# Retention per-head RMS statistics for heads 0 to 2 moved to a block-transpose, partial-sum and small-matmul path

A Trainium2 kernel in raw Bass, reviewed for correctness before it was run.

## The reference

~~~python
import jax, jax.numpy as jnp
from jax import lax
import numpy as np
D_MODEL = 1024
BATCH = 1
SEQ = 512
DEPTH = 2
CHUNK = 64
N_MIXERS = 2
EPS = 1e-6
A_HEADS = 16
A_HEAD_DIM = 64
A_KV_HEADS = 2
A_GROUP = A_HEADS // A_KV_HEADS
A_WINDOW = 128
A_WINDOW_CHUNKS = A_WINDOW // CHUNK
ROPE_THETA = 500000.0
ROPE_DIM = A_HEAD_DIM // 4
A_Q_COLS = A_HEADS * A_HEAD_DIM
A_KV_COLS = A_KV_HEADS * A_HEAD_DIM
A_IN_COLS = A_Q_COLS + 2 * A_KV_COLS
R_HEADS = 4
R_QK_DIM = D_MODEL // R_HEADS
R_V_DIM = 2 * D_MODEL // R_HEADS
R_ROT_BASE = 10000.0
R_QK_COLS = R_HEADS * R_QK_DIM
R_V_COLS = R_HEADS * R_V_DIM
R_IN_COLS = 2 * R_QK_COLS + 2 * R_V_COLS
D_FF = 2816
CONV_WIDTH = 3
N_A_LAYERS = (DEPTH + 1) // 2
N_B_LAYERS = DEPTH // 2
kernel_name = "hybrid_swa_sink_retention_convffn"
def rmsnorm(x, g):
    xf = x.astype(jnp.float32)
    y = xf * lax.rsqrt(jnp.mean(xf * xf, axis=-1, keepdims=True) + EPS)
    return (y * g.astype(jnp.float32)).astype(x.dtype)
def rotary(x, pos, base, rot_dim):
    half = rot_dim // 2
    inv_freq = base ** (-jnp.arange(half, dtype=jnp.float32) * 2.0 / rot_dim)
    ang = pos[:, None] * inv_freq[None, :]
    cos = jnp.cos(ang)[:, None, :].astype(x.dtype)
    sin = jnp.sin(ang)[:, None, :].astype(x.dtype)
    x1 = x[..., :half]
    x2 = x[..., half:rot_dim]
    return jnp.concatenate([x1 * cos - x2 * sin, x2 * cos + x1 * sin, x[..., rot_dim:]], axis=-1)
def swa_sink_attention(h, w_qkv, w_o, q_gain, k_gain, sinks):
    B, S, _ = h.shape
    nc = S // CHUNK
    qkv = h @ w_qkv
    q, k, v = jnp.split(qkv, [A_Q_COLS, A_Q_COLS + A_KV_COLS], axis=-1)
    q = q.reshape(B, S, A_HEADS, A_HEAD_DIM)
    k = k.reshape(B, S, A_KV_HEADS, A_HEAD_DIM)
    v = v.reshape(B, S, A_KV_HEADS, A_HEAD_DIM)
    q = rmsnorm(q, q_gain)
    k = rmsnorm(k, k_gain)
    pos = jnp.arange(S, dtype=jnp.float32)
    q = rotary(q, pos, ROPE_THETA, ROPE_DIM)
    k = rotary(k, pos, ROPE_THETA, ROPE_DIM)
    qb = q.reshape(B, nc, CHUNK, A_KV_HEADS, A_GROUP, A_HEAD_DIM)
    pad = A_WINDOW_CHUNKS - 1
    kp = jnp.pad(k.reshape(B, nc, CHUNK, A_KV_HEADS, A_HEAD_DIM), ((0, 0), (pad, 0), (0, 0), (0, 0), (0, 0)))
    vp = jnp.pad(v.reshape(B, nc, CHUNK, A_KV_HEADS, A_HEAD_DIM), ((0, 0), (pad, 0), (0, 0), (0, 0), (0, 0)))
    kb = jnp.concatenate([kp[:, j:j + nc] for j in range(A_WINDOW_CHUNKS)], axis=2)
    vb = jnp.concatenate([vp[:, j:j + nc] for j in range(A_WINDOW_CHUNKS)], axis=2)
    src_chunk = jnp.arange(nc)[:, None] - pad + jnp.arange(A_WINDOW_CHUNKS)[None, :]
    valid = jnp.repeat(src_chunk >= 0, CHUNK, axis=1)
    scores = jnp.einsum('bnqhgd,bnkhd->bnhgqk', qb, kb, preferred_element_type=jnp.float32)
    scores = scores * (A_HEAD_DIM ** -0.5)
    scores = jnp.where(valid[None, :, None, None, None, :], scores, jnp.float32(-1e30))
    sink = sinks.astype(jnp.float32).reshape(A_KV_HEADS, A_GROUP)[None, None, :, :, None, None]
    m = jnp.maximum(jnp.max(scores, axis=-1, keepdims=True), sink)
    p = jnp.exp(scores - m)
    probs = p / (jnp.sum(p, axis=-1, keepdims=True) + jnp.exp(sink - m))
    out = jnp.einsum('bnhgqk,bnkhd->bnqhgd', probs.astype(v.dtype), vb)
    return out.reshape(B, S, A_Q_COLS) @ w_o
def retention(h, w_in, w_o):
    B, S, _ = h.shape
    nc = S // CHUNK
    q, k, v, g = jnp.split(h @ w_in, [R_QK_COLS, 2 * R_QK_COLS, 2 * R_QK_COLS + R_V_COLS], axis=-1)
    q = q.reshape(B, S, R_HEADS, R_QK_DIM)
    k = k.reshape(B, S, R_HEADS, R_QK_DIM)
    v = v.reshape(B, S, R_HEADS, R_V_DIM)
    pos = jnp.arange(S, dtype=jnp.float32)
    q = rotary(q, pos, R_ROT_BASE, R_QK_DIM)
    k = rotary(k, pos, R_ROT_BASE, R_QK_DIM) * jnp.asarray(R_QK_DIM ** -0.5, dtype=k.dtype)
    dt = q.dtype
    log_gamma = jnp.log1p(-jnp.power(2.0, -5.0 - jnp.arange(R_HEADS, dtype=jnp.float32)))
    idx = jnp.arange(CHUNK, dtype=jnp.float32)
    intra = jnp.exp(log_gamma[:, None, None] * jnp.abs(idx[:, None] - idx[None, :])).astype(dt)
    q_dec = jnp.exp(log_gamma[:, None] * (idx + 1.0)).astype(dt)[None, :, :, None]
    k_dec = jnp.exp(log_gamma[:, None] * (CHUNK - 1.0 - idx)).astype(dt)[None, :, :, None]
    chunk_dec = jnp.exp(log_gamma * CHUNK).astype(dt)[None, :, None, None]
    def to_chunks(t):
        return t.reshape(B, nc, CHUNK, R_HEADS, t.shape[-1]).transpose(1, 0, 3, 2, 4)
    def step(state, inp):
        qi, ki, vi = inp
        s = jnp.einsum('bhqd,bhkd->bhqk', qi, ki) * intra
        o = jnp.einsum('bhqk,bhkv->bhqv', s, vi) + jnp.einsum('bhqd,bhdv->bhqv', qi, state) * q_dec
        state = state * chunk_dec + jnp.einsum('bhkd,bhkv->bhdv', ki * k_dec, vi)
        return state, o
    state0 = jnp.zeros((B, R_HEADS, R_QK_DIM, R_V_DIM), dt)
    _, o = lax.scan(step, state0, (to_chunks(q), to_chunks(k), to_chunks(v)))
    o = o.transpose(1, 0, 3, 2, 4).reshape(B, S, R_HEADS, R_V_DIM)
    of = o.astype(jnp.float32)
    o = (of * lax.rsqrt(jnp.mean(of * of, axis=-1, keepdims=True) + EPS)).astype(dt)
    return (jax.nn.silu(g) * o.reshape(B, S, R_V_COLS)) @ w_o
def conv_ffn(h, w_up, conv_w, conv_b, w_down):
    u = h @ w_up
    u = lax.conv_general_dilated(u, conv_w, window_strides=(1,), padding=[(CONV_WIDTH - 1, 0)],
                                 dimension_numbers=('NWC', 'WIO', 'NWC'),
                                 feature_group_count=2 * D_FF) + conv_b
    a, b = jnp.split(u, 2, axis=-1)
    return (jax.nn.gelu(a, approximate=False) * b) @ w_down
def setup_inputs(seed: int = 0) -> dict:
    key = jax.random.key(seed)
    ks = jax.random.split(key, 14)
    f32 = jnp.float32
    def w(k, shape, fan_in):
        return jax.random.normal(k, shape, f32) * (fan_in ** -0.5)
    return {
        "x": jax.random.normal(ks[0], (BATCH, SEQ, D_MODEL), f32),
        "norm1_g": 1.0 + 0.02 * jax.random.normal(ks[1], (DEPTH, D_MODEL), f32),
        "norm2_g": 1.0 + 0.02 * jax.random.normal(ks[2], (DEPTH, D_MODEL), f32),
        "attn_w_qkv": w(ks[3], (N_A_LAYERS, D_MODEL, A_IN_COLS), D_MODEL),
        "attn_w_o": w(ks[4], (N_A_LAYERS, A_Q_COLS, D_MODEL), A_Q_COLS),
        "attn_q_gain": 1.0 + 0.02 * jax.random.normal(ks[5], (N_A_LAYERS, A_HEAD_DIM), f32),
        "attn_k_gain": 1.0 + 0.02 * jax.random.normal(ks[6], (N_A_LAYERS, A_HEAD_DIM), f32),
        "attn_sinks": 0.5 * jax.random.normal(ks[7], (N_A_LAYERS, A_HEADS), f32),
        "ret_w_in": w(ks[8], (N_B_LAYERS, D_MODEL, R_IN_COLS), D_MODEL),
        "ret_w_o": w(ks[9], (N_B_LAYERS, R_V_COLS, D_MODEL), R_V_COLS),
        "ffn_w_up": w(ks[10], (DEPTH, D_MODEL, 2 * D_FF), D_MODEL),
        "ffn_conv_w": w(ks[11], (DEPTH, CONV_WIDTH, 1, 2 * D_FF), CONV_WIDTH),
        "ffn_conv_b": 0.01 * jax.random.normal(ks[12], (DEPTH, 2 * D_FF), f32),
        "ffn_w_down": w(ks[13], (DEPTH, D_FF, D_MODEL), D_FF),
    }
def reference(x, norm1_g, norm2_g, attn_w_qkv, attn_w_o, attn_q_gain, attn_k_gain, attn_sinks,
              ret_w_in, ret_w_o, ffn_w_up, ffn_conv_w, ffn_conv_b, ffn_w_down):
    for i in range(DEPTH):
        j = i // N_MIXERS
        h = rmsnorm(x, norm1_g[i])
        if i % N_MIXERS == 0:
            x = x + swa_sink_attention(h, attn_w_qkv[j], attn_w_o[j], attn_q_gain[j], attn_k_gain[j], attn_sinks[j])
        else:
            x = x + retention(h, ret_w_in[j], ret_w_o[j])
        h = rmsnorm(x, norm2_g[i])
        x = x + conv_ffn(h, ffn_w_up[i], ffn_conv_w[i], ffn_conv_b[i], ffn_w_down[i])
    return x
_drawn_inputs = setup_inputs
def setup_inputs(seed=0):
    import zlib
    import numpy as np
    out = dict(_drawn_inputs(seed))
    spreads = {}
    factors = {'attn_q_gain': 8.0,
     'attn_k_gain': 8.0,
     'attn_sinks': 8.0,
     'ffn_conv_b': 4.667,
     'norm2_g': 2.923}
    for name, (base, spread) in spreads.items():
        noise = np.random.default_rng([zlib.crc32(name.encode()), seed]).standard_normal(out[name].shape)
        drawn = base * np.exp(spread * noise) if base else spread * noise
        out[name] = __import__('jax').numpy.asarray(drawn.astype(out[name].dtype))
    for name, factor in factors.items():
        out[name] = (out[name] * factor).astype(out[name].dtype)
    return out
~~~

## The kernel before

This version passed the check below.

Parts that the change does not touch are left out, as marked.

~~~python
from contextlib import ExitStack
import numpy as np
import concourse.bass as bass
from concourse import mybir
F32 = mybir.dt.float32
F32R = mybir.dt.float32r
ALU = mybir.AluOpType
ACT = mybir.ActivationFunctionType
AX = mybir.AxisListType
P = 128
D = 1024
S = 512
KT = D // P
PT = S // P
EPS = 1e-6
CHUNK = 64
NCH = S // CHUNK
A_DH, A_KVH = 64, 2
A_ROT = A_DH // 4
A_SCALE = A_DH ** -0.5
ROPE_THETA = 500000.0
R_HEADS = 4
R_QK = D // R_HEADS
R_V = 2 * D // R_HEADS
R_BASE = 10000.0
RV_T = R_V // P
D_FF = 2816
FT = D_FF // P
KH = FT // 2
UW = 2048
DW = KH * P
KVC = 256
KV_ACT = 3
WARM_COLS = 256
WARM_MMS = 6
PAIR_KV = 0
PAIR_Q = 1
PAIR_WO = 3
PAIR_UP = (5, 40)
PAIR_DN = (5 + FT // 2, 40 + FT // 2)
PAIR_RET = PAIR_DN[0] + KT
assert PAIR_RET == 24 and PAIR_RET + 4 * R_HEADS == PAIR_UP[1]
C_DMAS = 6
NORM_A, NORM_F0, NORM_R, NORM_F1 = range(4)
SQ_BASE = (0, KT, 2 * KT, 3 * KT + R_HEADS * RV_T)
SQ_HEAD = 3 * KT
XE_WH, XE_WO, XE_DN0 = 0, KT, 2 * KT
XE_RO = 3 * KT
XE_DN1 = 3 * KT + R_HEADS * KT
TD_QKV = 0
TD_WO = 9
TD_UP0 = TD_WO + 12
TD_RO = TD_UP0 + FT
TD_UP1 = TD_RO + 6 * R_HEADS
ST_A, ST_F0, ST_R, ST_HEAD, ST_F1 = 0, 1, 2, 3, 3 + R_HEADS
ROW_F0, ROW_R, ROW_HEAD, ROW_F1 = 0, 1, 2, 1 + R_HEADS
def trunk(nc, xT, w_kv, w_q, w_ao, w_up0, w_dn0, w_ret, w_up1, w_dn1, gains, conv, gain_col, gain_rot, sinks,
          ident_d, rot_a, rot_r, decay, root_mem, out):
    ctx = ExitStack()
    with ctx:
        def sb(name, shape, dt=F32, scope=ctx):
            return scope.enter_context(nc.sbuf_tensor(name, shape, dt))
        def sem(name):
            return ctx.enter_context(nc.semaphore(name))
        x = sb("x", [P, KT, S])
# ... lines 66 to 72 left out
        ident = sb("ident", [P, P])
        ones = sb("ones", [P, 1])
        warm = sb("warm", [P, 1])
        mhalf = sb("mhalf", [P, 32])
        sq = sb("sq", [P, 2, S])
        ssum = sb("ssum", [P, S])
        var = sb("var", [P, 2, PT])
        rcol = sb("rcol", [P, 2, PT])
        rbc = sb("rbc", [P, 2, S])
        root = sb("root", [PT, P])
        ps = ctx.enter_context(nc.psum_tensor("ps", [P, 8, S], F32))
        att = ExitStack()
        qn = sb("qn", [P, PT, D], scope=att)
        qT = sb("qT", [P, NCH, KT, CHUNK], scope=att)
        a_hi = sb("a_hi", [P, KT, S], F32R, scope=att)
        a_lo = sb("a_lo", [P, KT, S], F32R, scope=att)
        kTo = sb("kTo", [P, A_KVH, PT, P], scope=att)
        kTe = sb("kTe", [P, A_KVH, PT, P], scope=att)
        kd = sb("kd", [P, PT, A_KVH, 2, A_DH], scope=att)
# ... lines 92 to 153 left out
        kv_in = [sem(f"kv_in{k}") for k in range(KT)]
        kv_hi_ok, kv_lo_ok = sem("kv_hi_ok"), sem("kv_lo_ok")
        cst = sem("cst")
        w_loaded = [sem("w_loaded0"), sem("w_loaded1")]
        w_hi_ok, w_lo_ok, w_used = sem("w_hi_ok"), sem("w_lo_ok"), sem("w_used")
        tile_done = sem("tile_done")
        h_hi_ok, h_ready = sem("h_hi_ok"), sem("h_ready")
        sq_ok, ssum_ok = sem("sq_ok"), sem("ssum_ok")
        col_done, var_ok, r_ok, bc_done, bc_ok = (sem(n) for n in ("col_done", "var_ok", "r_ok", "bc_done", "bc_ok"))
        row_done, row_ok, row_out, row_in = (sem(n) for n in ("row_done", "row_ok", "row_out", "row_in"))
        xe_ok = sem("xe_ok")
        v_ok, ve_ok = sem("v_ok"), sem("ve_ok")
        evar_ok = sem("evar_ok")
        ksq_ok, kss_ok, kvar_ok, ks_ok, kn_ok, krot_ok = (sem(n) for n in (
            "ksq_ok", "kss_ok", "kvar_ok", "ks_ok", "kn_ok", "krot_ok"))
        qsq_ok, qss_ok, qvar_ok, qs_ok, qn_ok, qrot_ok = (sem(n) for n in (
            "qsq_ok", "qss_ok", "qvar_ok", "qs_ok", "qn_ok", "qrot_ok"))
        pool_step = sem("pool_step")
        kt_done, kt_ok, qt_done, qt_ok = (sem(n) for n in ("kt_done", "kt_ok", "qt_done", "qt_ok"))
# ... lines 173 to 189 left out
        def q_sums(eng, n):
            if n % PT < PT - 1:
                eng.wait_ge(tile_done, TD_QKV + 3 * (n // PT + 1) + n % PT + 1)
            else:
                eng.wait_ge(w_used, 2 * (n // PT + 2))
        def w_sums(eng, h, m):
            if m % 4 < 3:
                eng.wait_ge(tile_done, TD_WO + 3 * (2 * h + m // 4) + m % 4 + 1)
            else:
                eng.wait_ge(w_used, 2 * (PAIR_WO + h) + m // 4 + 1)
        def w_bank(h, m):
            return m % 4 if h else 6 + m % 2
        def score_bank(g, par):
            return 2 * (g % 2) + par
        KT_BANK, TT_BANK, PV_BANK = 2, 4, 5
        GROUPS = [(g // NCH, g % NCH) for g in range(A_KVH * NCH)]
        def kv_cols(k):
            return 1, slice(k * KVC, (k + 1) * KVC)
        def kv_load(eng, k):
            if k < KT:
                s, cols = kv_cols(k)
                landed = w_loaded[1] if k == KT - 1 else kv_in[k]
                eng.dma_start(raw[:, s, cols], w_kv[:, cols]).then_inc(landed, 16)
        def kv_wait(eng, part, unit_done, k):
            if k % 4 == 3:
                eng.wait_ge(unit_done, k // 4 + 1)
            else:
                eng.wait_ge(part, k - k // 4 + 1)
        @block.sync
        def _(sp):
            def load(src, pair, s, cols):
                sp.wait_ge(w_lo_ok, 2 * pair + s - 1)
                sp.dma_start(raw[:, s, 0:cols], src).then_inc(w_loaded[s], 16)
            for k in range(KT):
                sp.dma_start(x[:, k, :], xT[k]).then_inc(x_in[k], 16)
                if k == 0:
                    kv_load(sp, 0)
                if k + 1 >= KV_ACT:
                    kv_load(sp, k + 1)
            sp.dma_start(raw[:, 0, 0:UW // 2], w_q[0][:, 0:UW // 2]).then_inc(q_in, 16)
            sp.dma_start(raw[:, 0, UW // 2:UW], w_q[0][:, UW // 2:UW]).then_inc(w_loaded[0], 16 * (PAIR_Q + 1))
            load(w_q[1], PAIR_Q, 1, UW)
            for s in range(2):
                load(w_q[2 + s], PAIR_Q + 1, s, UW)
            for j in range(2):
                for s in range(2):
                    load(w_ao[2 * j + s], PAIR_WO + j, s, UW)
            def rows(src, i):
                return src[bass.ds(i, 1), :, :].rearrange("o p f -> (o p) f")
            def spread(row, which):
                sp.wait_ge(row_ok, row + 1)
                sp.dma_start(root_mem, root[:, :]).then_inc(row_out, 16)
                sp.wait_ge(row_out, 16 * row + 16)
                sp.dma_start(rbc[:, which, :],
                             root_mem.rearrange("t p -> (t p)").unsqueeze(0).to_broadcast([P, S])).then_inc(row_in, 16)
            def mlp(layer, w_up, w_dn):
                for j in range(2):
                    for s in range(2):
                        load(w_up[2 * j + s], PAIR_UP[layer] + j, s, UW)
                spread(ROW_F1 if layer else ROW_F0, 0)
                with sp.Fori(2, FT // 2) as j:
# ... lines 251 to 259 left out
            spread(ROW_R, 0)
            for j in range(2, 4):
                for s in range(2):
                    load(w_ret[2 * j + s], PAIR_RET + j, s, UW)
            with sp.Fori(0, R_HEADS - 1) as h:
                for i in range(4):
                    for s in range(2):
                        load(rows(w_ret, 8 * h + 2 * (4 + i) + s), PAIR_RET + 4 * h + 4 + i, s, UW)
                        if i == 0 and s == 0:
                            spread(ROW_HEAD + h, 1)
            mlp(1, w_up1, w_dn1)
            for m in range(KT - 1):
                sp.wait_ge(xe_ok, XE_DN1 + m + 1)
                sp.dma_start(out[m], x[:, m, :]).then_inc(o_out, 16)
            sp.wait_ge(xe_ok, XE_DN1 + KT)
            sp.dma_start(out[KT - 1][:, 0:S // 2], x[:, KT - 1, 0:S // 2]).then_inc(o_out, 16)
            sp.wait_ge(o_out, 16 * (KT + 1))
        @block.scalar
        def _(act):
# ... lines 279 to 281 left out
            def split(pair, s, cols):
                act.wait_ge(w_loaded[s], 16 * (pair + 1))
                act.wait_ge(w_used, 2 * pair + s - 1)
                nc.scalar.activation(w_hi[:, s, 0:cols], raw[:, s, 0:cols], ACT.Copy).then_inc(w_hi_ok, 1)
            def hi_part(norm, m):
                nc.scalar.activation(h_hi[:, m, :], x[:, m, :], ACT.Copy,
# ... lines 288 to 290 left out
                square(SQ_BASE[norm], m, x[:, m, :])
            def square(base, m, src):
                n = base + m
                if not (isinstance(n, int) and n < 2):
                    act.wait_ge(ssum_ok, n - 1)
                nc.scalar.activation(sq[:, m % 2, :], src, ACT.Square).then_inc(sq_ok, 1)
            def broadcast_out(which, bank):
                act.wait_ge(bc_done, 1)
                nc.scalar.activation(rbc[:, which, :], ps[:, bank, :], ACT.Copy).then_inc(bc_ok, 1)
            def root_out(row, bank=7):
                act.wait_ge(row_done, row + 1)
                nc.scalar.activation(root[:, :], ps[0:PT, bank, 0:P], ACT.Copy).then_inc(row_ok, 1)
            act.wait_ge(warm_ok, 1)
            nc.scalar.activation(warm[:, :], warm[:, :], ACT.Copy)
            act.wait_ge(g_in, 16)
            for k in range(KT):
                s, cols = kv_cols(k)
                if k == 0:
                    act.wait_ge(x_in[k], 16)
                    hi_part(NORM_A, k)
                act.wait_ge(w_loaded[1] if k == KT - 1 else kv_in[k], 16)
                nc.scalar.activation(w_hi[:, s, cols], raw[:, s, cols],
                                     ACT.Copy).then_inc(w_hi_ok if k % 4 == 3 else kv_hi_ok, 1)
                if k > 0:
                    act.wait_ge(x_in[k], 16)
                    hi_part(NORM_A, k)
            act.wait_ge(q_in, 16)
            nc.scalar.activation(w_hi[:, 0, 0:UW // 2], raw[:, 0, 0:UW // 2], ACT.Copy).then_inc(q_hi_half, 1)
            act.wait_ge(w_loaded[0], 16 * (PAIR_Q + 1))
            nc.scalar.activation(w_hi[:, 0, UW // 2:UW], raw[:, 0, UW // 2:UW], ACT.Copy).then_inc(w_hi_ok, 1)
            def x_square(k):
                nc.scalar.activation(xsq[:, k, :], x[:, k, :], ACT.Square).then_inc(sq_ok, 1)
            def key_square(t):
                if t < PT - 1:
                    act.wait_ge(tile_done, TD_QKV + t + 1)
                else:
                    act.wait_ge(w_used, 2)
                nc.scalar.activation(sqq[:, 0, t * P:(t + 1) * P], ps[:, t, 0:P], ACT.Square).then_inc(ksq_ok, 1)
            def values_in(t):
                if t == 0:
                    act.wait_ge(r_ok, ST_A + 1)
                    act.wait_ge(kn_ok, 1)
                nc.scalar.activation(va[:, t, :], ps[:, t, P:2 * P], ACT.Copy,
# ... lines 334 to 486 left out
            def qkvg(h, first, final=False):
# ... lines 488 to 496 left out
                split(pv + 1, 0, UW)
                act.wait_ge(w_used, 2 * pv + 2)
                for t in range(PT):
                    nc.scalar.activation(v_hi[:, t, :], ps[:, 4 + t, :], ACT.Copy,
                                         scale=rcol[:, 0, t:t + 1]).then_inc(vhi_ok, 1)
                split(pv + 1, 1, UW)
                for t in range(PT):
                    w = S - t * P
                    act.wait_ge(pf_ok, 4 * h + t + 1)
                    nc.scalar.activation(p_hi[:, t, 0:w], pf[:, t % 2, 0:w], ACT.Copy).then_inc(phi_ok, 1)
                for m in range(2):
                    gate(h, m)
# ... lines 509 to 513 left out
                if final:
                    broadcast_out(1, bank=5)
                    for m in range(2):
                        out_hi(h, m)
                    gate(h, 3)
                    for m in range(2, RV_T):
                        out_hi(h, m)
                    split(pv + 2, 1, UW)
                else:
                    root_out(ROW_HEAD + h, bank=5)
                    split(pv + 2, 1, UW)
                    gate(h, 3)
                    for m in range(RV_T):
                        out_hi(h, m)
            def gate(h, m):
                act.wait_ge(gx_ok, 4 * h + m + 1)
                nc.scalar.activation(sg[:, m, :], sg[:, m, :], ACT.Silu).then_inc(sg_ok, 1)
            def out_hi(h, m):
                act.wait_ge(ot_ok, 4 * h + m + 1)
                nc.scalar.activation(o_hi[:, m, :], sg[:, m, :], ACT.Copy).then_inc(ohi_ok, 1)
            def rotated(h, s):
                for i in range(2):
                    act.wait_ge(rot_ok, 4 * h + 2 * s + i + 1)
                    nc.scalar.activation(qk_hi[:, 2 * s + i, :], rt[:, 2 * i, :], ACT.Copy).then_inc(qhi_ok, 1)
            act.wait_ge(w_used, 2 * PAIR_RET)
            act.dma_start(tab, rot_r).then_inc(r_in, 16)
            act.dma_start(dec[:, :, :], decay).then_inc(r_in, 16)
# ... lines 541 to 545 left out
            for m in range(KT):
                act.wait_ge(xe_ok, XE_RO + KT * (R_HEADS - 1) + m + 1)
                hi_part(NORM_F1, m)
                square(SQ_BASE[NORM_F1], m, x[:, m, :])
# ... lines 550 to 556 left out
        def _(dve):
# ... lines 558 to 562 left out
                dve.wait_ge(h_hi_ok, KT * norm + m + 1)
                nc.vector.scalar_tensor_tensor(lm, xm, g, hm.bitcast(F32), ALU.mult,
                                               ALU.subtract).then_inc(h_ready, 1)
            def lo_static(norm, m):
                lo_tile(norm, m, x[:, m, :], h_hi[:, m, :], h_lo[:, m, :], gain[:, norm, m:m + 1])
            def variance(n, which, width, bank=6):
                dve.wait_ge(col_done, n + 1)
                nc.vector.tensor_scalar(var[:, which, :], ps[:, bank, 0:PT], 1.0 / width, EPS, ALU.mult,
                                        ALU.add).then_inc(var_ok, 1)
            def add_tile(m, bank):
                nc.vector.tensor_tensor(x[:, m, :], ps[:, bank, :], x[:, m, :], ALU.add).then_inc(xe_ok, 1)
            nc.vector.memset(warm[:, :], 0.0).then_inc(warm_ok, 1)
            nc.vector.memset(sq[:, 0, 0:WARM_COLS], 0.0).then_inc(zero_ok, 1)
            for k in range(KT):
                s, cols = kv_cols(k)
                if k == 0:
                    lo_static(NORM_A, k)
                kv_wait(dve, kv_hi_ok, w_hi_ok, k)
                nc.vector.tensor_tensor(w_lo[:, s, cols], raw[:, s, cols], w_hi[:, s, cols].bitcast(F32),
# ... lines 582 to 590 left out
            def x_add(m):
                dve.wait_ge(sq_ok, SQ_BASE[NORM_A] + m + 1)
                if m == 1:
                    nc.vector.tensor_tensor(ssum[:, :], xsq[:, 0, :], xsq[:, 1, :], ALU.add).then_inc(ssum_ok, 2)
                else:
                    dve.wait_ge(ssum_ok, SQ_BASE[NORM_A] + m)
                    nc.vector.tensor_tensor(ssum[:, :], ssum[:, :], xsq[:, m, :], ALU.add).then_inc(ssum_ok, 1)
            def x_variance():
                variance(ST_A, 0, D, bank=7)
                dve.wait_ge(var_ok, ST_A + 1)
                nc.vector.tensor_scalar(evar[:, :], var[:, 0, :], EPS, None, ALU.mult).then_inc(evar_ok, 1)
            def keys_var():
                dve.wait_ge(ksq_ok, PT)
                nc.vector.tensor_reduce(kss[:, :, :].rearrange("p t h -> p (t h)"),
                                        sqq[:, 0, :].rearrange("p (h d) -> p h d", d=A_DH),
                                        AX.X, ALU.add).then_inc(kss_ok, 1)
                dve.wait_ge(kss_ok, 1)
                dve.wait_ge(evar_ok, 1)
                nc.vector.scalar_tensor_tensor(kvar[:, :, :], kss[:, :, :], 1.0 / A_DH,
                                               evar[:, :].unsqueeze(2).to_broadcast([P, PT, A_KVH]),
                                               ALU.mult, ALU.add).then_inc(kvar_ok, 1)
            def keys_norm():
                dve.wait_ge(ks_ok, 1)
                nc.vector.tensor_tensor(kd[:, :, :, 0, :], ps[:, 0:PT, 0:P].rearrange("p t (h d) -> p t h d", d=A_DH),
                                        ks[:, :, :].unsqueeze(3).to_broadcast([P, PT, A_KVH, A_DH]),
                                        ALU.mult).then_inc(kn_ok, 1)
                dve.wait_ge(c_in, 16 * C_DMAS)
                nc.vector.tensor_scalar(nsink[:, :, :], sink[:, :, :], -1.0, None, ALU.mult).then_inc(nsink_ok, 1)
                dve.wait_ge(nsink_ok, 1)
            def q_var(n):
                t = n % PT
                dve.wait_ge(qsq_ok, n + 1)
                nc.vector.tensor_reduce(qss[:, n % 2, :], sqq[:, (n + 1) % 2, :].rearrange("p (h d) -> p h d", d=A_DH),
                                        AX.X, ALU.add).then_inc(qss_ok, 1)
                dve.wait_ge(qss_ok, n + 1)
                nc.vector.tensor_scalar(qvar[:, n % 2, :], qss[:, n % 2, :], 1.0 / A_DH, evar[:, t:t + 1],
                                        ALU.mult, ALU.add).then_inc(qvar_ok, 1)
            def q_norm(n):
                t, cb = n % PT, n // PT
# ... lines 630 to 640 left out
            def softmax_top(g):
# ... lines 642 to 646 left out
                nc.vector.tensor_reduce(mx[:, r, :].rearrange("p (a i) -> p a i", i=2),
                                        ps[:, b0:b0 + 2, 0:2 * P].rearrange("p a (i k) -> p a i k", k=P)[:, :, :, 0:nk],
                                        AX.X, ALU.max).then_inc(mx_ok, 1)
                dve.wait_ge(mx_ok, g + 1)
                nc.vector.scalar_tensor_tensor(nm[:, r, :], mx[:, r, :], -A_SCALE, nsink[:, c, :], ALU.mult,
                                               ALU.min).then_inc(nm_ok, 1)
                dve.wait_ge(nm_ok, g + 1)
                nc.vector.tensor_tensor(dm[:, r, :], sink[:, c, :], nm[:, r, :], ALU.add).then_inc(dm_ok, 1)
            def softmax_bottom(g):
                r = g % 2
                dve.wait_ge(ex_ok, g + 1)
                nc.vector.tensor_tensor(den[:, r, :], sm[:, r, :], es[:, r, :], ALU.add).then_inc(den_ok, 1)
                dve.wait_ge(den_ok, g + 1)
                nc.vector.reciprocal(rd[:, r, :], den[:, r, :]).then_inc(rd_ok, 1)
# ... lines 661 to 858 left out
            def qkvg(h, first, final=False):
# ... lines 860 to 893 left out
                def gate_in(m):
                    nc.vector.tensor_tensor(sg[:, m, :], ps[:, 4 + m, :], rbc[:, 0, :], ALU.mult).then_inc(gx_ok, 1)
                def normalised(m):
                    dve.wait_ge(sq_ok, SQ_HEAD + 4 * h + m + 1)
                    nc.vector.tensor_tensor(rt[:, m, :], ps[:, m, :], rbc[:, 1, :], ALU.mult).then_inc(on_ok, 1)
                def gated(m):
                    dve.wait_ge(sg_ok, 4 * h + m + 1)
                    dve.wait_ge(on_ok, 4 * h + m + 1)
                    nc.vector.tensor_tensor(sg[:, m, :], rt[:, m, :], sg[:, m, :], ALU.mult).then_inc(ot_ok, 1)
                def o_lo_part(m):
                    dve.wait_ge(ohi_ok, 4 * h + m + 1)
                    nc.vector.tensor_tensor(o_lo[:, m, :], sg[:, m, :], o_hi[:, m, :].bitcast(F32),
                                            ALU.subtract).then_inc(olo_ok, 1)
                dve.wait_ge(w_used, 2 * (pv + 1) + 1)
                for m in range(2):
                    gate_in(m)
                split(pv + 2, 0, UW)
                variance(ST_HEAD + h, 1, R_V, bank=4)
                dve.wait_ge(g_done, h + 1)
                gate_in(2)
                if final:
                    dve.wait_ge(bc_ok, 1)
                    for m in range(2):
                        normalised(m)
                        gated(m)
                    o_lo_part(0)
                    o_lo_part(1)
                    dve.wait_ge(w_used, 2 * (pv + 1) + 2)
                    gate_in(3)
                    for m in range(2, RV_T):
# ... lines 924 to 928 left out
                else:
                    dve.wait_ge(w_used, 2 * (pv + 1) + 2)
                    gate_in(3)
                    dve.wait_ge(row_in, 16 * (ROW_HEAD + 1) + 16 * h)
                    normalised(0)
                    gated(0)
# ... lines 935 to 945 left out
            def add_head(h, s, e, p):
                if e < 3:
                    dve.wait_ge(tile_done, TD_RO + 6 * h + 3 * s + e + 1)
                else:
                    dve.wait_ge(w_used, 2 * p + s + 1)
                add_tile(4 * s + e, e)
            def add_square(base, m):
                dve.wait_ge(sq_ok, base + m + 1)
                if m == 1:
                    nc.vector.tensor_tensor(ssum[:, :], sq[:, 0, :], sq[:, 1, :], ALU.add).then_inc(ssum_ok, 2)
                else:
                    dve.wait_ge(ssum_ok, base + m)
                    nc.vector.tensor_tensor(ssum[:, :], ssum[:, :], sq[:, m % 2, :], ALU.add).then_inc(ssum_ok, 1)
            dve.wait_ge(r_in, 32)
            variance(ST_R, 0, D)
# ... lines 961 to 977 left out
        def _(pool):
            steps = [0]
            def step(ins):
                steps[0] += 1
                ins.then_inc(pool_step, 1)
                pool.wait_ge(pool_step, steps[0])
            nc.gpsimd.memset(ones[:, :], 1.0).then_inc(cst, 1)
            nc.gpsimd.memset(mhalf[:, :], -0.5).then_inc(cst, 1)
            pool.wait_ge(cst, 2)
            nc.gpsimd.memset(ve[CHUNK:P, 0, :], 0.0).then_inc(cst, 1)
            pool.wait_ge(cst, 3)
            step(nc.gpsimd.tensor_tensor(ks[:, 0, 0:1], ones[:, :], mhalf[:, 0:1], ALU.pow))
            pool.wait_ge(w_loaded[0], 16 * (PAIR_Q + 1))
            for dst, src in ((gcol[:, :], gain_col), (grot[:, :, :, :], gain_rot), (rota[:, :, :, :], rot_a),
                             (ident[:, :], ident_d),
                             (sink[:, :, :], sinks), (cvec[:, :, :, :], conv)):
                pool.dma_start(dst, src).then_inc(c_in, 16)
            def add_square(base, m):
                if m == 0:
                    return
                pool.wait_ge(sq_ok, base + m + 1)
                if m == 1:
                    nc.gpsimd.tensor_tensor(ssum[:, :], sq[:, 0, :], sq[:, 1, :], ALU.add).then_inc(ssum_ok, 2)
                else:
                    pool.wait_ge(ssum_ok, base + m)
                    nc.gpsimd.tensor_tensor(ssum[:, :], ssum[:, :], sq[:, m % 2, :], ALU.add).then_inc(ssum_ok, 1)
            def add_squares(base, tiles):
                for m in range(tiles):
                    add_square(base, m)
            def inv_root(n, which):
                pool.wait_ge(var_ok, n + 1)
                nc.gpsimd.tensor_tensor(rcol[:, which, :], var[:, which, :], mhalf[:, 0:PT],
                                        ALU.pow).then_inc(r_ok, 1)
            pool.wait_ge(c_in, 16 * C_DMAS)
            for i in range(2):
                for cs in range(2):
                    last = nc.gpsimd.tensor_tensor(rotg[:, i, cs, :, :], rota[:, cs, :, :],
                                                   grot[:, i, cs, :].unsqueeze(1).to_broadcast([P, PT, A_ROT]),
                                                   ALU.mult)
            step(last)
            pool.wait_ge(kvar_ok, 1)
            nc.gpsimd.tensor_tensor(ks[:, :, :].rearrange("p t h -> p (t h)"), kvar[:, :, :].rearrange("p t h -> p (t h)"),
                                    mhalf[:, 0:8], ALU.pow).then_inc(ks_ok, 1)
            inv_root(ST_A, 0)
            half = A_ROT // 2
            kv = kd[:, :, :, 0, :]
            kra, krb = (r[:, :, :].rearrange("p (t h) d -> p t h d", h=A_KVH) for r in (ra, rb))
            pool.wait_ge(kn_ok, 1)
            nc.gpsimd.tensor_tensor(kra, kv[:, :, :, 0:A_ROT],
                                    rotg[:, 1, 0, :, :].unsqueeze(2).to_broadcast([P, PT, A_KVH, A_ROT]), ALU.mult)
# ... lines 1028 to 1032 left out
            step(nc.gpsimd.tensor_tensor(kv[:, :, :, 0:A_ROT], kra, krb, ALU.add))
            nc.gpsimd.tensor_copy(kd[:, :, :, 1, :], kv).then_inc(krot_ok, 1)
            pool.wait_ge(krot_ok, 1)
            def q_root(n):
                pool.wait_ge(qvar_ok, n + 1)
                nc.gpsimd.tensor_tensor(qs[:, n % 2, :], qvar[:, n % 2, :], mhalf[:, 0:8], ALU.pow).then_inc(qs_ok, 1)
            def q_rotate(n):
                t, cb = n % PT, n // PT
                v = qn[:, t, cb * S:(cb + 1) * S].rearrange("p (h d) -> p h d", d=A_DH)
                tb = rotg[:, 0, :, t, :]
                pool.wait_ge(qn_ok, n + 1)
                if n > 0:
                    pool.wait_ge(qrot_ok, n)
                nc.gpsimd.tensor_tensor(ra[:, :, :], v[:, :, 0:A_ROT],
                                        tb[:, 0, :].unsqueeze(1).to_broadcast([P, 8, A_ROT]), ALU.mult)
                nc.gpsimd.tensor_tensor(rb[:, :, 0:half], v[:, :, half:A_ROT],
                                        tb[:, 1, 0:half].unsqueeze(1).to_broadcast([P, 8, half]), ALU.mult)
                step(nc.gpsimd.tensor_tensor(rb[:, :, half:A_ROT], v[:, :, 0:half],
                                             tb[:, 1, half:A_ROT].unsqueeze(1).to_broadcast([P, 8, half]), ALU.mult))
                nc.gpsimd.tensor_tensor(v[:, :, 0:A_ROT], ra[:, :, :], rb[:, :, :], ALU.add).then_inc(qrot_ok, 1)
            def probs(g):
                c, n = GROUPS[g]
                r = g % 2
                nk = CHUNK if n == 0 else P
                if g >= 2:
                    pool.wait_ge(pt_done, g - 1)
                if n == 0:
                    nc.gpsimd.memset(pn[:, r, :, CHUNK:P], 0.0).then_inc(pz_ok, 1)
# ... lines 1061 to 1064 left out
            def even_values():
                pool.wait_ge(v_ok, 4)
                nc.gpsimd.tensor_copy(ve[0:CHUNK, :, :], va[0:CHUNK, :, :]).then_inc(ve_ok, 1)
                pool.wait_ge(ve_ok, 1)
                nc.gpsimd.tensor_copy(ve[CHUNK:P, 1:PT, :], va[CHUNK:P, 0:PT - 1, :]).then_inc(ve_ok, 1)
                pool.wait_ge(ve_ok, 2)
            q_root(0)
            q_rotate(0)
# ... lines 1073 to 1103 left out
            add_squares(SQ_BASE[NORM_F0], KT)
            pool.wait_ge(w_used, 2 * PAIR_UP[0])
            nc.gpsimd.memset(u[:, :, 0:2], 0.0).then_inc(cst, 1)
            inv_root(ST_F0, 0)
            add_squares(SQ_BASE[NORM_R], KT)
            inv_root(ST_R, 0)
            pool.wait_ge(r_in, 32)
            pool.wait_ge(row_in, 16 * (ROW_R + 1))
            for i in range(2):
                nc.gpsimd.tensor_tensor(csr[:, i, :], tab[:, i, :], rbc[:, 0, :], ALU.mult).then_inc(csr_ok, 1)
            def qkvg(h, first):
                for s in range(2):
                    for i, op in ((0, ALU.subtract), (1, ALU.add)):
                        pool.wait_ge(rt_ok, 4 * h + 2 * s + i + 1)
                        nc.gpsimd.tensor_tensor(rt[:, 2 * i, :], rt[:, 2 * i, :], rt[:, 2 * i + 1, :],
                                                op).then_inc(rot_ok, 1)
                add_squares(SQ_HEAD + 4 * h, RV_T)
                inv_root(ST_HEAD + h, 1)
            qkvg(0, True)
            with pool.Fori(1, R_HEADS) as h:
                qkvg(h, False)
            pool.wait_ge(w_used, 2 * PAIR_UP[1])
            nc.gpsimd.memset(u[:, :, 0:2], 0.0).then_inc(cst, 1)
            inv_root(ST_F1, 0)
        @block.tensor
        def _(pe):
            def mm3(dst, st, mv, start, stop):
                nc.tensor.matmul(dst, st[0], mv[0], start=start, stop=False)
                nc.tensor.matmul(dst, st[0], mv[1], start=False, stop=False)
                return nc.tensor.matmul(dst, st[1], mv[0], start=False, stop=stop)
# ... lines 1134 to 1136 left out
                return h_hi[:, k, c0:c1], h_lo[:, k, c0:c1]
            def unit(pair, s):
                pe.wait_ge(w_lo_ok, 2 * pair + s + 1)
            def columns(n, squares, bank=6):
                pe.wait_ge(ssum_ok, squares)
                for t in range(PT):
                    last = nc.tensor.matmul(ps[:, bank, t:t + 1], ssum[:, t * P:(t + 1) * P], ones[:, :],
                                            start=True, stop=True)
                last.then_inc(col_done, 1)
            def root_row(n, which, bank=7):
                pe.wait_ge(r_ok, n + 1)
                nc.tensor.transpose(ps[0:PT, bank, 0:P], rcol[:, which, :], ident[:, :]).then_inc(row_done, 1)
            def broadcast(n, which, bank):
                pe.wait_ge(r_ok, n + 1)
                for t in range(PT):
                    last = nc.tensor.matmul(ps[:, bank, t * P:(t + 1) * P],
                                            rcol[:, which, t:t + 1].to_broadcast([P, P]), ident[:, :],
                                            start=True, stop=True)
                last.then_inc(bc_done, 1)
# ... lines 1156 to 1159 left out
            for k in range(KT):
# ... lines 1161 to 1168 left out
                if k % 4 == 3:
                    last.then_inc(w_used, 1)
            def q_half(cb, t, s, half):
                for k4 in range(2 * half, 2 * half + 2):
# ... lines 1173 to 1175 left out
                if half == 1 and t == PT - 1:
                    last.then_inc(w_used, 1)
                elif half == 1 and s == 1:
                    last.then_inc(tile_done, 1)
# ... lines 1180 to 1413 left out
            def qkvg(h, first, final=False):
                p0 = PAIR_RET if first else PAIR_RET + 4 * h - 1
                for s in range(2):
                    unit(p0, s)
                    for e in range(2):
# ... lines 1419 to 1435 left out
                        if e == 1:
                            last.then_inc(w_used, 1)
                        if first and s == 0 and e == 0:
                            columns(ST_R, SQ_BASE[NORM_R] + KT)
# ... lines 1440 to 1442 left out
                for s in range(2):
                    unit(pv, s)
                    for t in range(PT):
                        if s == 0 and t % 2 == 0:
                            pe.wait_ge(rt_ok, 4 * h + t + 2)
                        for k4 in range(4):
                            k = 4 * s + k4
                            last = mm3(ps[:, 4 + t, :], hidden(k, t * P, (t + 1) * P),
                                       weights(s, k4 * S, (k4 + 1) * S), k == 0, k == KT - 1)
                    last.then_inc(w_used, 1)
                pe.wait_ge(qlo_ok, 4 * h + 4)
                for t in range(PT):
# ... lines 1455 to 1460 left out
                    last.then_inc(rs_done, 1)
                def gate_part(m, first_k, last_k):
                    for k in range(first_k, last_k):
                        c = (m % 2 * KT + k) * P
# ... lines 1465 to 1467 left out
                for m in range(2):
                    pe.wait_ge(vlo_ok, 4 * h + m + 1)
                    last = gate_part(m, 0, KT)
                last.then_inc(w_used, 1)
                pe.wait_ge(plo_ok, 4 * h + 4)
                for m in range(RV_T):
                    for t in range(PT):
                        w = S - t * P
                        last = mm3(ps[:, m, t * P:S], (v_hi[:, t, m * P:(m + 1) * P], v_lo[:, t, m * P:(m + 1) * P]),
                                   (p_hi[:, t, 0:w], p_lo[:, t, 0:w]), t == 0, t == PT - 1)
                    last.then_inc(o_done, 1)
                unit(pv + 1, 1)
                pe.wait_ge(vlo_ok, 4 * h + 4)
                gate_part(2, 0, 6)
                pe.wait_ge(gx_ok, 4 * h + 2)
                columns(ST_HEAD + h, SQ_HEAD + 4 * (h + 1), bank=4)
                gate_part(2, 6, KT).then_inc(g_done, 1)
                gate_part(3, 0, 1)
                if final:
                    broadcast(ST_HEAD + h, 1, bank=5)
                else:
                    root_row(ST_HEAD + h, 1, bank=5)
                gate_part(3, 1, KT).then_inc(w_used, 1)
            def project(h, p):
                def part(s, e, first_k, last_k):
                    for k in range(first_k, last_k):
                        if s == 0 and e == 0:
                            pe.wait_ge(olo_ok, 4 * h + k + 1)
                        c = (e * RV_T + k) * P
                        done = mm3(ps[:, e, :], weights(s, c, c + P), (o_hi[:, k, :], o_lo[:, k, :]),
                                   k == 0, k == RV_T - 1)
                    return done
# ... lines 1500 to 1503 left out
                for e in range(4):
                    part(0, e, 2, RV_T).then_inc(w_used if e == 3 else tile_done, 1)
                unit(p, 1)
                for e in range(4):
                    pe.wait_ge(xe_ok, XE_RO + KT * h + e + 1)
                    part(1, e, 0, RV_T).then_inc(w_used if e == 3 else tile_done, 1)
            qkvg(0, True)
            with pe.Fori(1, R_HEADS - 1) as h:
# ... lines 1512 to 1530 left out
def kernel(x, norm1_g, norm2_g, attn_w_qkv, attn_w_o, attn_q_gain, attn_k_gain, attn_sinks,
# ... lines 1532 to 1534 left out
    A = np.asarray
# ... lines 1536 to 1580 left out
    args = [nc.dram_tensor(f"in_{n}", a.shape, F32, kind="ExternalInput").ap() for n, a in arrays.items()]
    out = nc.dram_tensor("out", (KT, P, S), F32, kind="ExternalOutput").ap()
    root_mem = nc.dram_tensor("root_mem", (PT, P), F32, kind="Internal").ap()
# ... lines 1584 to 1592 left out
~~~

## The change

For the three heads that are not final, the sum of squares over a head's value columns is no longer formed by four `ones` matmuls on TensorE. VectorE transposes `ssum` in 32×32 blocks and reduces each block, leaving a [128, 16] partial. One matmul with a 0/1 selector folds the four partition blocks into a [32, 16] result. The inverse root is taken on those 32 partitions, turned by a small identity matmul into a [16, 32] row layout, and sent through `root_mem` to `rbc`. This replaces the fp32 column matmuls and the full transpose, and lets gate tiles 2 and 3 cover the statistics' latency.

~~~diff
--- before.py
+++ after.py
@@ -52,8 +52,10 @@
 TD_UP0 = TD_WO + 12
 TD_RO = TD_UP0 + FT
 TD_UP1 = TD_RO + 6 * R_HEADS
 ST_A, ST_F0, ST_R, ST_HEAD, ST_F1 = 0, 1, 2, 3, 3 + R_HEADS
+XT = 32
+XB = S // XT
 ROW_F0, ROW_R, ROW_HEAD, ROW_F1 = 0, 1, 2, 1 + R_HEADS
 def trunk(nc, xT, w_kv, w_q, w_ao, w_up0, w_dn0, w_ret, w_up1, w_dn1, gains, conv, gain_col, gain_rot, sinks,
           ident_d, rot_a, rot_r, decay, root_mem, out):
     ctx = ExitStack()
@@ -78,9 +80,12 @@
         ssum = sb("ssum", [P, S])
         var = sb("var", [P, 2, PT])
         rcol = sb("rcol", [P, 2, PT])
         rbc = sb("rbc", [P, 2, S])
-        root = sb("root", [PT, P])
+        root = sb("root", [XB, P])
+        sel = sb("sel", [P, XT])
+        part = sb("part", [P, 4, XB])
+        ctx.enter_context(nc.sbuf_tensor("spare", [P, XT], F32))
         ps = ctx.enter_context(nc.psum_tensor("ps", [P, 8, S], F32))
         att = ExitStack()
         qn = sb("qn", [P, PT, D], scope=att)
         qT = sb("qT", [P, NCH, KT, CHUNK], scope=att)
@@ -159,8 +164,9 @@
         tile_done = sem("tile_done")
         h_hi_ok, h_ready = sem("h_hi_ok"), sem("h_ready")
         sq_ok, ssum_ok = sem("sq_ok"), sem("ssum_ok")
         col_done, var_ok, r_ok, bc_done, bc_ok = (sem(n) for n in ("col_done", "var_ok", "r_ok", "bc_done", "bc_ok"))
+        sel_ok, turn_ok, part_ok = (sem(n) for n in ("sel_ok", "turn_ok", "part_ok"))
         row_done, row_ok, row_out, row_in = (sem(n) for n in ("row_done", "row_ok", "row_out", "row_in"))
         xe_ok = sem("xe_ok")
         v_ok, ve_ok = sem("v_ok"), sem("ve_ok")
         evar_ok = sem("evar_ok")
@@ -235,11 +241,14 @@
                 for s in range(2):
                     load(w_ao[2 * j + s], PAIR_WO + j, s, UW)
             def rows(src, i):
                 return src[bass.ds(i, 1), :, :].rearrange("o p f -> (o p) f")
-            def spread(row, which):
+            def spread(row, which, crossed=False):
                 sp.wait_ge(row_ok, row + 1)
-                sp.dma_start(root_mem, root[:, :]).then_inc(row_out, 16)
+                if crossed:
+                    sp.dma_start(root_mem.rearrange("t (c j) -> (t c) j", j=XT), root[:, 0:XT]).then_inc(row_out, 16)
+                else:
+                    sp.dma_start(root_mem, root[0:PT, :]).then_inc(row_out, 16)
                 sp.wait_ge(row_out, 16 * row + 16)
                 sp.dma_start(rbc[:, which, :],
                              root_mem.rearrange("t p -> (t p)").unsqueeze(0).to_broadcast([P, S])).then_inc(row_in, 16)
             def mlp(layer, w_up, w_dn):
@@ -265,9 +274,9 @@
                 for i in range(4):
                     for s in range(2):
                         load(rows(w_ret, 8 * h + 2 * (4 + i) + s), PAIR_RET + 4 * h + 4 + i, s, UW)
                         if i == 0 and s == 0:
-                            spread(ROW_HEAD + h, 1)
+                            spread(ROW_HEAD + h, 1, crossed=True)
             mlp(1, w_up1, w_dn1)
             for m in range(KT - 1):
                 sp.wait_ge(xe_ok, XE_DN1 + m + 1)
                 sp.dma_start(out[m], x[:, m, :]).then_inc(o_out, 16)
@@ -296,11 +305,14 @@
                 nc.scalar.activation(sq[:, m % 2, :], src, ACT.Square).then_inc(sq_ok, 1)
             def broadcast_out(which, bank):
                 act.wait_ge(bc_done, 1)
                 nc.scalar.activation(rbc[:, which, :], ps[:, bank, :], ACT.Copy).then_inc(bc_ok, 1)
-            def root_out(row, bank=7):
+            def root_out(row, bank=7, crossed=False):
                 act.wait_ge(row_done, row + 1)
-                nc.scalar.activation(root[:, :], ps[0:PT, bank, 0:P], ACT.Copy).then_inc(row_ok, 1)
+                if crossed:
+                    nc.scalar.activation(root[:, 0:XT], ps[0:XB, bank, 0:XT], ACT.Copy).then_inc(row_ok, 1)
+                else:
+                    nc.scalar.activation(root[0:PT, :], ps[0:PT, bank, 0:P], ACT.Copy).then_inc(row_ok, 1)
             act.wait_ge(warm_ok, 1)
             nc.scalar.activation(warm[:, :], warm[:, :], ACT.Copy)
             act.wait_ge(g_in, 16)
             for k in range(KT):
@@ -519,9 +531,9 @@
                     for m in range(2, RV_T):
                         out_hi(h, m)
                     split(pv + 2, 1, UW)
                 else:
-                    root_out(ROW_HEAD + h, bank=5)
+                    root_out(ROW_HEAD + h, bank=5, crossed=True)
                     split(pv + 2, 1, UW)
                     gate(h, 3)
                     for m in range(RV_T):
                         out_hi(h, m)
@@ -568,8 +580,18 @@
             def variance(n, which, width, bank=6):
                 dve.wait_ge(col_done, n + 1)
                 nc.vector.tensor_scalar(var[:, which, :], ps[:, bank, 0:PT], 1.0 / width, EPS, ALU.mult,
                                         ALU.add).then_inc(var_ok, 1)
+            def cross_sums(n, squares):
+                dve.wait_ge(ssum_ok, squares)
+                nc.vector.transpose(sq[:, 0, :], ssum[:, :]).then_inc(turn_ok, 1)
+                dve.wait_ge(turn_ok, n + 1)
+                nc.vector.tensor_reduce(part[:, 0, :], sq[:, 0, :].rearrange("p (c i) -> p c i", i=XT), AX.X,
+                                        ALU.add).then_inc(part_ok, 1)
+            def cross_variance(n, width, bank=6):
+                dve.wait_ge(col_done, n + 1)
+                nc.vector.tensor_scalar(part[0:XT, 1, :], ps[0:XT, bank, 0:XB], 1.0 / width, EPS, ALU.mult,
+                                        ALU.add).then_inc(var_ok, 1)
             def add_tile(m, bank):
                 nc.vector.tensor_tensor(x[:, m, :], ps[:, bank, :], x[:, m, :], ALU.add).then_inc(xe_ok, 1)
             nc.vector.memset(warm[:, :], 0.0).then_inc(warm_ok, 1)
             nc.vector.memset(sq[:, 0, 0:WARM_COLS], 0.0).then_inc(zero_ok, 1)
@@ -615,8 +637,10 @@
                                         ks[:, :, :].unsqueeze(3).to_broadcast([P, PT, A_KVH, A_DH]),
                                         ALU.mult).then_inc(kn_ok, 1)
                 dve.wait_ge(c_in, 16 * C_DMAS)
                 nc.vector.tensor_scalar(nsink[:, :, :], sink[:, :, :], -1.0, None, ALU.mult).then_inc(nsink_ok, 1)
+                nc.vector.tensor_reduce(sel[:, :], ident[:, :].rearrange("p (b j) -> p j b", j=XT), AX.X,
+                                        ALU.add).then_inc(sel_ok, 1)
                 dve.wait_ge(nsink_ok, 1)
             def q_var(n):
                 t = n % PT
                 dve.wait_ge(qsq_ok, n + 1)
@@ -907,9 +931,13 @@
                 dve.wait_ge(w_used, 2 * (pv + 1) + 1)
                 for m in range(2):
                     gate_in(m)
                 split(pv + 2, 0, UW)
-                variance(ST_HEAD + h, 1, R_V, bank=4)
+                if final:
+                    variance(ST_HEAD + h, 1, R_V, bank=4)
+                else:
+                    cross_sums(h, SQ_HEAD + 4 * h + 4)
+                    cross_variance(ST_HEAD + h, R_V, bank=4)
                 dve.wait_ge(g_done, h + 1)
                 gate_in(2)
                 if final:
                     dve.wait_ge(bc_ok, 1)
@@ -1007,8 +1035,11 @@
             def inv_root(n, which):
                 pool.wait_ge(var_ok, n + 1)
                 nc.gpsimd.tensor_tensor(rcol[:, which, :], var[:, which, :], mhalf[:, 0:PT],
                                         ALU.pow).then_inc(r_ok, 1)
+            def cross_root(n):
+                pool.wait_ge(var_ok, n + 1)
+                nc.gpsimd.tensor_tensor(part[0:XT, 2, :], part[0:XT, 1, :], mhalf[0:XT, 0:XB], ALU.pow).then_inc(r_ok, 1)
             pool.wait_ge(c_in, 16 * C_DMAS)
             for i in range(2):
                 for cs in range(2):
                     last = nc.gpsimd.tensor_tensor(rotg[:, i, cs, :, :], rota[:, cs, :, :],
@@ -1110,19 +1141,22 @@
             pool.wait_ge(r_in, 32)
             pool.wait_ge(row_in, 16 * (ROW_R + 1))
             for i in range(2):
                 nc.gpsimd.tensor_tensor(csr[:, i, :], tab[:, i, :], rbc[:, 0, :], ALU.mult).then_inc(csr_ok, 1)
-            def qkvg(h, first):
+            def qkvg(h, final=False):
                 for s in range(2):
                     for i, op in ((0, ALU.subtract), (1, ALU.add)):
                         pool.wait_ge(rt_ok, 4 * h + 2 * s + i + 1)
                         nc.gpsimd.tensor_tensor(rt[:, 2 * i, :], rt[:, 2 * i, :], rt[:, 2 * i + 1, :],
                                                 op).then_inc(rot_ok, 1)
                 add_squares(SQ_HEAD + 4 * h, RV_T)
-                inv_root(ST_HEAD + h, 1)
-            qkvg(0, True)
-            with pool.Fori(1, R_HEADS) as h:
-                qkvg(h, False)
+                if final:
+                    inv_root(ST_HEAD + h, 1)
+                else:
+                    cross_root(ST_HEAD + h)
+            with pool.Fori(0, R_HEADS - 1) as h:
+                qkvg(h)
+            qkvg(R_HEADS - 1, True)
             pool.wait_ge(w_used, 2 * PAIR_UP[1])
             nc.gpsimd.memset(u[:, :, 0:2], 0.0).then_inc(cst, 1)
             inv_root(ST_F1, 0)
         @block.tensor
@@ -1142,8 +1176,14 @@
                 for t in range(PT):
                     last = nc.tensor.matmul(ps[:, bank, t:t + 1], ssum[:, t * P:(t + 1) * P], ones[:, :],
                                             start=True, stop=True)
                 last.then_inc(col_done, 1)
+            def cross_columns(bank=6):
+                nc.tensor.matmul(ps[0:XT, bank, 0:XB], sel[:, :], part[:, 0, :], start=True,
+                                 stop=True).then_inc(col_done, 1)
+            def cross_row(bank=7):
+                nc.tensor.matmul(ps[0:XB, bank, 0:XT], part[0:XT, 2, :], ident[0:XT, 0:XT], start=True,
+                                 stop=True).then_inc(row_done, 1)
             def root_row(n, which, bank=7):
                 pe.wait_ge(r_ok, n + 1)
                 nc.tensor.transpose(ps[0:PT, bank, 0:P], rcol[:, which, :], ident[:, :]).then_inc(row_done, 1)
             def broadcast(n, which, bank):
@@ -1477,18 +1517,27 @@
                                    (p_hi[:, t, 0:w], p_lo[:, t, 0:w]), t == 0, t == PT - 1)
                     last.then_inc(o_done, 1)
                 unit(pv + 1, 1)
                 pe.wait_ge(vlo_ok, 4 * h + 4)
-                gate_part(2, 0, 6)
-                pe.wait_ge(gx_ok, 4 * h + 2)
-                columns(ST_HEAD + h, SQ_HEAD + 4 * (h + 1), bank=4)
-                gate_part(2, 6, KT).then_inc(g_done, 1)
-                gate_part(3, 0, 1)
                 if final:
+                    gate_part(2, 0, 6)
+                    pe.wait_ge(gx_ok, 4 * h + 2)
+                    columns(ST_HEAD + h, SQ_HEAD + 4 * (h + 1), bank=4)
+                    gate_part(2, 6, KT).then_inc(g_done, 1)
+                    gate_part(3, 0, 1)
                     broadcast(ST_HEAD + h, 1, bank=5)
+                    gate_part(3, 1, KT).then_inc(w_used, 1)
                 else:
-                    root_row(ST_HEAD + h, 1, bank=5)
-                gate_part(3, 1, KT).then_inc(w_used, 1)
+                    gate_part(2, 0, KT).then_inc(g_done, 1)
+                    pe.wait_ge(gx_ok, 4 * h + 2)
+                    pe.wait_ge(part_ok, h + 1)
+                    gate_part(3, 0, 1)
+                    cross_columns(bank=4)
+                    gate_part(3, 1, 6)
+                    pe.wait_ge(r_ok, ST_HEAD + h + 1)
+                    gate_part(3, 6, 7)
+                    cross_row(bank=5)
+                    gate_part(3, 7, KT).then_inc(w_used, 1)
             def project(h, p):
                 def part(s, e, first_k, last_k):
                     for k in range(first_k, last_k):
                         if s == 0 and e == 0:
~~~

## The check

The check is the build for the chip, then a run in the instruction-level simulator with its race detector on. The run must end, and the outputs must be finite and agree with the reference within bounds. The ways it can end:

A. it passes
B. a data race: two accesses to the same memory (SBUF, PSUM or DRAM) that nothing orders, a PSUM bank conflict among them
C. a semaphore race: a wait that different increments can meet, or an increment or clear that is not ordered with a wait and can change what the wait sees
D. deadlock or hang: instructions wait on each other for ever, whether the build finds the cycle, the simulator stops, or the run times out
E. NaN or inf turns up in an output or on the way
F. wrong values: finite, but they differ from the reference by more than the check allows
G. a read of memory that was never written or still holds another tile's data, or an access out of bounds
H. the build refuses the kernel: no space, an operand or instruction that the hardware rules do not allow, or a check of the builder such as low-precision accumulation
I. the chip stops the program with an error

## The review, before the run

**Layout.** After the block transpose, `sq[32b+i, 0, 32c+j]` is `ssum[32b+j, 32c+i]`. Reducing `"p (c i) -> p c i"` over the innermost 32 gives `part[32b+i, 0, c]`, block b's sum for position 32c+i.
- `sel` reduces `ident` viewed as `"p (b j) -> p j b"`, so it is 1 exactly where p % 32 == j. `cross_columns` therefore yields the full sum of position 32c+m at `[m, c]`.
- `cross_row` gives `[c, i]`, the root of position 32c+i.
- `root_mem.rearrange("t (c j) -> (t c) j", j=XT)` puts row r at flat address 32r. That matches the flat broadcast read.
- The divisor is still `R_V`, and `mhalf` is 32 wide against the 16 used.

**`sel`, the least trusted place.** `sel_ok` is incremented and no shown line waits on it. PE reads `sel` only after `pe.wait_ge(part_ok, h + 1)`. That increment comes from a much later VectorE instruction, and the queue is strictly FIFO. The passing kernel already relies on this: Pool issues four `rotg` writes and only the last carries `step(last)`. Its input `ident` is covered by `dve.wait_ge(c_in, 16 * C_DMAS)`.

**`sq[:, 0, :]` reuse.** The transpose waits for `ssum_ok` at `SQ_HEAD + 4*h + 4`, so Pool's last add of this head is done.
- The next head's ACT square waits for `ssum_ok >= n - 1`, which is met too early to protect the transposed data.
- Another chain protects it: reduce → `part_ok` → `cross_columns` → `col_done` → `cross_variance` → `gate_in(2)` → `gx_ok` → ACT `gate`. ACT reaches the next head's squares only after that.
- The same chain keeps Pool from rewriting `ssum` under the transpose.
- Transpose to reduce on one engine is guarded by `turn_ok, n + 1`, with n = h and one increment per head.

**`part`.** Slot 0 is rewritten only after `col_done` of the previous head. Slots 1 and 2 are rewritten after VectorE's `row_in` wait. That wait implies `row_ok`, `row_done` and `r_ok`, so both Pool's read and PE's read are over.

**Counts.**
- `col_done`, `var_ok` and `r_ok` stand at 3 before head 0 and gain one per head, matching `ST_HEAD + h + 1`.
- `row_done` is 2 before head 0 and matches `ROW_HEAD + h + 1`.
- `row_out` still gains 16 per spread.
- Pool now loops over heads 0 to 2 and peels head 3, agreeing with the `final` branch of the other engines.

**PSUM.** Banks 4 and 5 held gate tiles 0 and 1. PE waits for `gx_ok, 4 * h + 2` before overwriting either. Gate tiles 2 and 3 accumulate in banks 6 and 7, so the small `start=True` matmuls clear no open group's bits. The Trainium skill's PSUM page limits that clearing to the written bank and quadrants. Tile 3's ranges 0–1, 1–6, 6–7 and 7–8 cover all eight k once.

**Deadlock.** `part_ok` needs ACT's four squares, which need `o_done` from earlier PE work and Pool's adds. In the old order `col_done` already required all four squares before `gate_in(2)`, so they precede `gate(h, 2)` on ACT. VectorE issues the reduce before waiting for `col_done`. PE's `r_ok` wait follows `cross_columns`. No cycle appears.

**Shapes and rules.** The VectorE transpose works on 32×32 blocks (the Trainium skill's VectorE page), and both dimensions, 128 and 512, are multiples of 32. All operands start at partition 0. `root` grows to 16 partitions, and the uncrossed users slice `0:PT`. Rows of `part` outside 0:32 in slots 1 and 2 are never read. The local function `part` inside `project` does not shadow the tensor for `cross_columns`, though omitted lines could hold another name clash.

**Space.** `sel`, `part` and `spare` add 128 + 256 + 128 = 512 bytes per partition. The full allocation is not visible, so a shortage cannot be excluded outright.

**Numerics.** Selector and identity are exact 0/1 in fp32, and only the summation order changes.

Chances: A 0.85, B 0.04, C 0.01, D 0.02, E 0.01, F 0.02, G 0.01, H 0.035, I 0.005.

Forecast: A

## The result

The version passed the check. It also gave the right result on a Trainium2 chip.

## Which parts matter

Each of these was run through the same check:

- the change without its part at lines 572 to 911 (from `def add_tile(m, bank):`) of the kernel before: deadlocked ("DeadlockException: Deadlock detected! / simulate(): machine quiescent with 46 timeline(s) still parked — deadlock: /   core 0 I-1005: parked on SemWait { wait: SyncWait { sync_type: semaphore, id: 206, ant_name: Some("gx_ok"), wait_mode: sem_ge_imm, wait_value: Some(3), wait_reg: None }, receive_overhead_ns: 8 }")
- the change without its part at lines 1121 to 1490 (from `inv_root(ST_HEAD + h, 1)`) of the kernel before: read memory that it had not written, or went out of bounds ("RuntimeError: Attempt to read data for sbuf tensor var (id: 20) accessed memory that's uninitialized")

## Why

The change holds because every read on the new path comes after its write, by a wait on the writer's semaphore or, for `sel`, on that of a later VectorE instruction, and each reused buffer is protected by a chain that ends before the next write.

**Path and layout.** `cross_sums` reduces each transposed 32-column block into `part[:, 0, :]`. `cross_columns` folds the four partition blocks with `sel`, and `cross_row` turns the [32, 16] roots into [16, 32]. `root_mem.rearrange("t (c j) -> (t c) j", j=XT)` puts row r at address 32r, matching the flat broadcast read.

**Two runs with a part left out.** Without the VectorE part, nothing increments `part_ok`.
- In code order, TensorE has `pe.wait_ge(part_ok, h + 1)` before `cross_columns(bank=4)`, which holds the `col_done` increment.
- VectorE then runs the old `variance(ST_HEAD + h, 1, R_V, bank=4)` before `gate_in(2)`, and ScalarE's `gate` needs `gate_in(2)`.
- So TensorE waits for VectorE's missing increment, VectorE waits for `col_done`, and ScalarE waits for `gx_ok`. The printed wait value 3 is 4·0 + 2 + 1, that is head 0, tile 2. Only this parked timeline is printed, without its engine's name, and the `gate(h, 2)` call is not among the shown lines; the other two waits are read from the code.

Without the Pool and TensorE part, VectorE writes `part[0:XT, 1, :]`, while Pool still calls `inv_root(ST_HEAD + h, 1)`, which reads `var[:, 1, :]`. The shown code has nothing left that writes that slot before head 0, and the message names `var`. This is also why Pool's loop had to become `pool.Fori(0, R_HEADS - 1)` with the last head peeled: only the final head still writes `var[:, 1, :]`.

**`sq` and `ssum`.** `dve.wait_ge(ssum_ok, squares)` with `SQ_HEAD + 4 * h + 4` puts the transpose after Pool's last add, which matters because the transpose reads `ssum`, which that add writes. The next head's squares come after ScalarE's `gate` for tile 2. That gate needs `gate_in(2)`, which follows the reduce on VectorE.

**Counts.** `cross_sums(h, ...)` waits on `turn_ok` at h + 1, one increment per head. Passing `ST_HEAD + h` would ask for 4 at head 0 with only one increment made, which is a hang (not run).

**PSUM.** Gate tile 3 is open in bank 7 while both small matmuls run with `start=True`. The calls name banks 4 and 5, and `pe.wait_ge(gx_ok, 4 * h + 2)` shows that VectorE has read both. The defaults are 6 and 7.
- Calling `cross_row` without a bank would clear the accumulate bits of tile 3's partial sum and lose it on the quadrant written (by the PSUM rule that the review cites; not run).
- `cross_columns` at its default would overwrite part of tile 2, partitions 0 to 31 and columns 0 to 15, before `gate_in(2)` reads it (not run).

**`sel`.** `sel_ok` has no wait in the shown code. TensorE's read is covered by waits on much later VectorE instructions, `part_ok` among them. `sel` is allocated outside the `att` scope, as are `part` and `root`.

**Not settled.** No run isolates `sel`, `turn_ok`, the bank arguments or the row view. The shown code never touches `spare`, so its purpose stays open.

## On a chip

A simulator pass alone leaves open whether real timing would expose a missing order. The Trainium skill's VectorE page reports that back-to-back VectorE instructions can read stale data on silicon without a semaphore, the case that `dve.wait_ge(turn_ok, n + 1)` closes between the transpose and the reduce. Here the version also gave the right result on a chip, but how many chip runs were made is not shown.

## The review in hindsight

The forecast was right. The deciding steps were tracing `sq[:, 0, :]` through `gx_ok` to ScalarE's `gate`, and seeing that the plain `ssum_ok >= n - 1` wait would not protect it. Counting `col_done`, `var_ok`, `r_ok` and `row_done` per head also mattered. So did checking that the calls name banks 4 and 5 while gate tiles 2 and 3 use 6 and 7.

The review noted that Pool "now loops over heads 0 to 2 and peels head 3, agreeing with the `final` branch". The second left-out run shows how much hangs on that agreement. The review's deadlock section traced what `part_ok` needs, and the first left-out run shows what happens when that producer is missing.

One argument is weaker than it looks. For `sel`, the review cited Pool's four `rotg` writes with one `step(last)` as precedent, but Pool is a different engine. The closing argument is on VectorE itself: `part_ok` fires when an instruction far later in the same in-order queue completes. The pass agrees with that conclusion but does not test it separately.

## What to carry to other kernels

When a statistic moves to a new buffer and new engines, check for every head and both branches that the writer, the root and the reader name the same buffer, and that each new semaphore has its increment on the path taken. The two left-out runs failed in just these ways: a wait with no increment, and a read of the old buffer that nobody wrote. When small `start=True` matmuls are slipped into an open accumulation, check that their bank is not the open one, defaults included, since on trn2 they clear that bank's accumulate bits in the quadrants they write.
